# A change to a kernel

A Trainium2 kernel in Tile. Each change is traced through the code before it is run; then its result is given, and at the end why.

## The inputs

From the reference program:

~~~python
D_MODEL = 1024
BATCH = 1
SEQ = 256
DEPTH = 2
N_MIXERS = 2
N_HGRN_LAYERS = (DEPTH + N_MIXERS - 1) // N_MIXERS
N_CONV_LAYERS = DEPTH // N_MIXERS
HG_DK = 128
HG_HEADS = D_MODEL // HG_DK
HG_DV = D_MODEL // HG_HEADS
HG_CHUNK = 64
HG_STREAMS = 5
CONV_WIDTH = 3
CONV_STREAMS = 3
MOE_GROUPS = 4
MOE_EXPERTS_PER_GROUP = 8
MOE_EXPERTS = MOE_GROUPS * MOE_EXPERTS_PER_GROUP
MOE_TOPK = 2
MOE_D_EXPERT = D_MODEL // 2
MOE_BLOCK = 256
DN_ALPHA = (2.0 * DEPTH) ** 0.25
DN_BETA = (8.0 * DEPTH) ** -0.25
LN_EPS = 1e-5
RMS_EPS = 1e-6
kernel_name = 'hybrid_hgrn2_shortconv_hmoe_deepnorm_encoder'
_drawn_inputs = setup_inputs
def setup_inputs(seed: int = 0) -> dict:
    key = jax.random.key(seed)
    ks = jax.random.split(key, 18)
    d = D_MODEL
    def nrm(k, shape, scale):
        return jax.random.normal(k, shape, jnp.float32) * scale
    return {
        'x': nrm(ks[0], (BATCH, SEQ, d), 1.0),
        'hg_w_in': nrm(ks[1], (N_HGRN_LAYERS, d, HG_STREAMS * d), d ** -0.5),
        'hg_lb_logits': nrm(ks[2], (DEPTH, 2, HG_HEADS * HG_DK), 0.5),
        'hg_norm_w': 1.0 + nrm(ks[3], (N_HGRN_LAYERS, HG_DV), 0.02),
        'hg_w_out': nrm(ks[4], (N_HGRN_LAYERS, d, d), DN_BETA * d ** -0.5),
        'cv_w_in': nrm(ks[5], (N_CONV_LAYERS, d, CONV_STREAMS * d), d ** -0.5),
        'cv_w': nrm(ks[6], (N_CONV_LAYERS, CONV_WIDTH, d), CONV_WIDTH ** -0.5),
        'cv_w_out': nrm(ks[7], (N_CONV_LAYERS, d, d), DN_BETA * d ** -0.5),
        'ln_g': 1.0 + nrm(ks[8], (DEPTH, 2, d), 0.02),
        'ln_b': nrm(ks[9], (DEPTH, 2, d), 0.02),
        'moe_w_group': nrm(ks[10], (DEPTH, d, MOE_GROUPS), d ** -0.5),
        'moe_b_group': nrm(ks[11], (DEPTH, MOE_GROUPS), 0.01),
        'moe_w_expert': nrm(ks[12], (DEPTH, d, MOE_EXPERTS), d ** -0.5),
        'moe_b_expert': nrm(ks[13], (DEPTH, MOE_EXPERTS), 0.01),
        'moe_w_up': nrm(ks[14], (DEPTH, MOE_EXPERTS, d, 2 * MOE_D_EXPERT), d ** -0.5),
        'moe_w_down': nrm(ks[15], (DEPTH, MOE_EXPERTS, MOE_D_EXPERT, d), DN_BETA * MOE_D_EXPERT ** -0.5),
    }
def setup_inputs(seed=0):
    import zlib
    import numpy as np
    out = dict(_drawn_inputs(seed))
    spreads = {}
    factors = {'hg_norm_w': 16.927, 'moe_b_group': 8.0, 'moe_b_expert': 6.909}
    for name, (base, spread) in spreads.items():
        noise = np.random.default_rng([zlib.crc32(name.encode()), seed]).standard_normal(out[name].shape)
        drawn = base * np.exp(spread * noise) if base else spread * noise
        out[name] = __import__('jax').numpy.asarray(drawn.astype(out[name].dtype))
    for name, factor in factors.items():
        out[name] = (out[name] * factor).astype(out[name].dtype)
    return out
~~~

## The kernel

This version passes the check below. Parts that the changes do not touch are left out, as marked.

~~~python
from collections import deque
from contextlib import ExitStack
import concourse.bass as bass
import concourse.tile as tile
from concourse import mybir
from concourse._compat import with_exitstack
from concourse.masks import make_identity
F32 = mybir.dt.float32
F32R = mybir.dt.float32r
I32 = mybir.dt.int32
U8 = mybir.dt.uint8
AF = mybir.ActivationFunctionType
ALU = mybir.AluOpType
AX = mybir.AxisListType
P = 128
D = 1024
T = 256
NT = 2
KD = 8
H = 8
NE = 32
NG = 4
EG = 8
CAP = 32
ALPHA = 4.0 ** 0.25
LN_EPS = 1e-5
BIG = 1.5e38
FAR = 4096.0
RMS_EPS = 1e-6
# ... lines 30 to 55 left out
):
    nc = tc.nc
    act, dve, pool, pe = nc.scalar, nc.vector, nc.gpsimd, nc.tensor
    const = ctx.enter_context(tc.tile_pool(name="const", bufs=1))
    pers = ctx.enter_context(tc.tile_pool(name="pers", bufs=1))
    small = ctx.enter_context(tc.tile_pool(name="small", bufs=2))
    ring1 = ctx.enter_context(tc.tile_pool(name="ring1", bufs=R1))
    psum = ctx.enter_context(tc.tile_pool(name="psum", bufs=2, space=bass.MemoryType.PSUM))
    ctx.enter_context(tc.manual_schedule())
    def bank(tag, bufs=2):
        return psum.tile([P, 512], F32, name=tag, tag=tag, bufs=bufs)
    ring = deque([ring1] * R1)
    def load(src, parts=1, between=None, queue=nc.sync):
        w = ring[0].tile([P, 2048], F32, name="w")
        ring.rotate(-1)
        k = src.shape[1]
        n = k // parts
        for i in range(0, k, n):
            queue.dma_start(w.rearrange("p (k c) -> p k c", k=k)[:, i:i + n], src[:, i:i + n])
            if between and not i:
                between()
        return w
    def load_halves(srcs):
        ws = []
        for _ in srcs:
            ws.append(ring[0].tile([P, 2048], F32, name="w"))
            ring.rotate(-1)
        for f in range(2):
            for w, s in zip(ws, srcs):
                for j in range(2):
                    fs = slice(f * 512, f * 512 + 512)
                    nc.sync.dma_start(w.rearrange("p (j c) -> p j c", j=2)[:, j, fs], s[:, j, fs])
        yield ws
    def without(pool_):
        rest = [p for p in ring if p is not pool_]
        ring.clear()
        ring.extend(rest)
    def cols(w, c0):
        return w.rearrange("(k p) c -> p k c", p=P)[:, :, c0:c0 + 256]
    def rows(w, r0):
        return w[r0:r0 + 256].rearrange("(a p) f -> p a f", p=P)
    xa = pers.tile([P, NT, D], F32, name="xa")
    xb = pers.tile([P, NT, D], F32, name="xb")
    def load_x(f):
        for t in range(NT):
            fs = slice(f * 512, f * 512 + 512)
            nc.sync.dma_start(xa[:, t, fs], x[0, t * P:(t + 1) * P, fs])
    ident = const.tile([P, P], F32, name="ident")
    make_identity(nc, ident)
    def keep_warm(n, tag="sc"):
        ps = bank(tag)
        for _ in range(n):
            pe.matmul(ps[:, 0:P], ident, ident, start=True, stop=True)
    keep_warm(9)
    ones = const.tile([P, P], F32, name="ones")
    dve.memset(ones, 1.0)
    before = const.tile([P, P], F32, name="before")
    pool.affine_select(out=before, in_=ones, pattern=[[1, P]], compare_op=ALU.is_gt, fill=0.0,
                       base=0, channel_multiplier=-1)
    slot = const.tile([P, CAP], F32, name="slot")
    pool.iota(slot, pattern=[[1, CAP]], base=0, channel_multiplier=0, allow_small_or_imprecise_dtypes=True)
    rank4 = const.tile([P, NG], F32, name="rank4")
    pool.iota(rank4, pattern=[[-1, NG]], base=NG, channel_multiplier=0, allow_small_or_imprecise_dtypes=True)
    dve.scalar_tensor_tensor(before, ident, FAR, before, ALU.mult, ALU.add)
    far = const.tile([1, NT * NE], F32, name="far")
    dve.memset(far, -FAR)
    top = const.tile([P, NT, 8], F32, name="top")
    dve.memset(top, 2.0 * BIG)
    thr = const.tile([P, 7], F32, name="thr")
    pool.iota(thr, pattern=[[CAP, 7]], base=CAP, channel_multiplier=0, allow_small_or_imprecise_dtypes=True)
    mhalf = const.tile([P, 4], F32, name="mhalf")
    pool.memset(mhalf, -0.5)
    fold = const.tile([P, 36], F32, name="fold")
    dve.tensor_tensor(fold, ident[:, 0:36], ident[:, 64:100], ALU.add)
    warm = const.tile([P, 1], F32, name="warm")
    act.activation(warm, ones[:, 0:1], AF.Tanh)
    load_x(0)
    par = const.tile([P, P], F32, name="par")
# ... lines 134 to 136 left out
    parT = const.tile([P, 64], F32, name="parT")
    lnT = const.tile([P, 96], F32, name="lnT")
    def lng(i):
        return lnT[:, 8 * i:8 * i + 8]
    def lnb(i):
        return lnT[:, 32 + 8 * i:40 + 8 * i]
    lbl = parT[:, 0:32].rearrange("p (l n) -> p l n", l=2)
    convw = lnT[:, 64:88].rearrange("p (j k) -> p j k", j=3)
    nwh = const.tile([P, 1], F32, name="nwh")
    fa = const.tile([P, 16], F32, name="fa")
    fb = const.tile([P, 16], F32, name="fb")
    ka = const.tile([P, 16], F32, name="ka")
    kb = const.tile([P, 16], F32, name="kb")
    def parameters():
        pp = bank("sc")
        pe.transpose(pp[:, 0:64], par[0:64], ident[0:64, 0:64])
        act.copy(parT, pp[:, 0:64])
        dve.tensor_scalar(nwh, parT[:, 32:33], 0.5, None, ALU.mult)
        lb4 = const.tile([P, 4, 16], F32, name="lb4")
        dve.tensor_tensor(lb4[:, 0], lbl[:, 0], lbl[:, 1], ALU.max)
        for l in range(2):
            dve.tensor_tensor(lb4[:, 1 + l], lbl[:, l], lb4[:, 0], ALU.subtract)
        act.activation(lb4[:, 1:3], lb4[:, 1:3], AF.Exp)
        dve.tensor_tensor(lb4[:, 2], lb4[:, 1], lb4[:, 2], ALU.add)
        dve.reciprocal(lb4[:, 2], lb4[:, 2])
        dve.tensor_tensor(lb4[:, 1], lb4[:, 1], lb4[:, 2], ALU.mult)
        dve.tensor_tensor(lb4[:, 3], lb4[:, 1], lb4[:, 1], ALU.subtract)
        dve.tensor_scalar(fa, lb4[:, 3], -0.5, 0.5, ALU.mult, ALU.add)
        dve.tensor_tensor(fb, fa, lb4[:, 3], ALU.add)
        dve.tensor_scalar(ka, fa, -0.5, None, ALU.mult)
        dve.tensor_scalar(kb, fa, 0.5, None, ALU.mult)
    wr = const.tile([P, KD, 64], F32, name="wr")
    pool.memset(wr, 0.0)
    br = const.tile([1, 36], F32, name="br")
    cb = const.tile([P, 36], F32, name="cb")
    def load_norms():
        par = const.tile([P, P], F32, name="par")
        nc.sync.dma_start(par[0:32], ln_g.rearrange("l i (k p) -> (l i k) p", p=P))
        nc.sync.dma_start(par[32:64], ln_b.rearrange("l i (k p) -> (l i k) p", p=P))
        nc.sync.dma_start(par[64:88], cv_w[0].rearrange("j (k p) -> (j k) p", p=P))
        return par
    def turn_norms(par):
        pp = bank("sc")
        pe.transpose(pp[:, 0:88], par[0:88], ident[0:88, 0:88])
        act.copy(lnT[:, 0:88], pp[:, 0:88])
    def load_router(l):
        w, b = wr, br
        nc.sync.dma_start(w[:, :, 0:4], moe_w_group[l].rearrange("(k p) g -> p k g", p=P))
        nc.sync.dma_start(w[:, :, 4:36], moe_w_expert[l].rearrange("(k p) g -> p k g", p=P))
        nc.sync.dma_start(b[:, 0:4], moe_b_group[l:l + 1])
        nc.sync.dma_start(b[:, 4:36], moe_b_expert[l:l + 1])
    def router(l, wb):
        w, b = wr, br
        i = 2 * l
        sh = [P, KD, 64]
        wb = wb().rearrange("p (k n) -> p k n", k=KD)
        r = small.tile([P, 64], F32, name="wsum", bufs=1)
        dve.tensor_tensor(wb, w, lnb(i)[:, :, None].to_broadcast(sh), ALU.mult)
        dve.tensor_reduce(r, wb.rearrange("p k n -> p n k"), AX.X, ALU.add)
        yield
        ps = bank("sc")
        pe.matmul(ps[:, 0:36], ones, r[:, 0:36], start=True, stop=False)
        pe.matmul(ps[:, 0:36], ones[0:1, :], b, start=False, stop=True)
        act.copy(cb, ps[:, 0:36])
        dve.tensor_tensor(w, w, lng(i)[:, :, None].to_broadcast(sh), ALU.mult)
        r = small.tile([P, 64], F32, name="wsum", bufs=1)
        dve.tensor_reduce(r, w.rearrange("p k n -> p n k"), AX.X, ALU.add)
        yield
        ps = bank("sc")
        pe.matmul(ps[:, 0:64], ones, r, start=True, stop=True)
        yield
        r = small.tile([P, 64], F32, name="wsum", bufs=1)
        dve.tensor_scalar(r, ps[:, 0:64], -1.0 / D, None, ALU.mult)
        dve.tensor_tensor(w, w, r[:, None, :].to_broadcast(sh), ALU.add)
    def transpose_x(src, evac, together=1):
        for k0 in range(0, KD // 2, together):
            vs = [bank("oa", 4).rearrange("p (k t) -> p k t", k=2) for _ in range(together)]
            for t in range(NT):
                for n, v in enumerate(vs):
                    for a in range(2):
                        k = 2 * (k0 + n) + a
                        pe.transpose(v[:, a, t * P:(t + 1) * P], src[:, t, k * P:(k + 1) * P], ident)
            for n, v in enumerate(vs):
                evac(k0 + n, v)
                yield
    def split(hi, lo, src, eng=None):
        act.activation(hi, src, AF.Copy)
        (eng or dve).tensor_tensor(lo, src, hi.bitcast(F32), ALU.subtract)
    class Quarters:
        def __init__(self, pool_, srcs, last=(0, 1, 2, 3), first=False, ahead=4, between=None, lo_on=(0, 1, 0, 1)):
            self.pool, self.srcs, self.ahead = pool_, iter(srcs), ahead
            self.left, self.last, self.between, self.lo_on = len(srcs), last, between, lo_on
            self.todo, self.done = [], []
            self.first = first
        def emit(self):
            if not self.todo:
                s = next(self.srcs, None)
                if s is None:
                    return
                if self.first:
                    w = load(s, 4, self.between)
                else:
                    w = load(s)
                self.left -= 1
                order = range(4) if self.left else self.last
                self.todo = [(n, w[:, q * 512:(q + 1) * 512]) for n, q in enumerate(order)]
            q, w = self.todo.pop(0)
            hi = self.pool.tile([P, 512], F32R, name="whi", bufs=5)
            lo = self.pool.tile([P, 512], F32R, name="wlo", bufs=5)
            split(hi, lo, w, dve if self.first else (dve, pool)[self.lo_on[q]])
            self.done.append((hi, lo))
            if not self.todo:
                self.first = False
        def take(self):
            while len(self.done) < self.ahead + 1 and (n := len(self.done)) is not None:
                self.emit()
                if len(self.done) == n:
                    break
            return self.done.pop(0)
    def proj_w(ps, xtl, ws):
        xt, xl = xtl
        for q in range(4):
            hi, lo = ws.take()
            hv = hi.rearrange("p (k c) -> p k c", k=2)
            lv = lo.rearrange("p (k c) -> p k c", k=2)
            for m in range(2):
                o = ps[:, m * T:(m + 1) * T]
                cs = slice(m * P, (m + 1) * P)
                for j in range(2):
                    k = 2 * q + j
                    pe.matmul(o, hv[:, j, cs], xt[:, k], start=k == 0 and m == 0, stop=False, skip_group_check=True)
                    pe.matmul(o, hv[:, j, cs], xl[:, k], start=False, stop=False, skip_group_check=True)
                    pe.matmul(o, lv[:, j, cs], xt[:, k], start=False, stop=k == KD - 1, skip_group_check=True)
            yield
    def proj_x(ps, xtl, ws):
        xt, xl = xtl
        for q in range(4):
            hi, lo = ws.take()
            hv = hi.rearrange("p (k c) -> p k c", k=2)
            lv = lo.rearrange("p (k c) -> p k c", k=2)
            for t in range(NT):
                o = ps[:, t * 256:(t + 1) * 256]
                ts = slice(t * P, (t + 1) * P)
                for j in range(2):
                    k = 2 * q + j
                    pe.matmul(o, xt[:, k, ts], hv[:, j], start=k == 0 and t == 0, stop=False, skip_group_check=True)
                    pe.matmul(o, xt[:, k, ts], lv[:, j], start=False, stop=False, skip_group_check=True)
                    pe.matmul(o, xl[:, k, ts], hv[:, j], start=False, stop=k == KD - 1, skip_group_check=True)
            yield
    def run(g):
        for _ in g:
            pass
    def chain(*gens):
        for g in gens:
            yield from g
    class Side:
        def __init__(self, gen, n, d, due=0, first=None):
            self.gen, self.n, self.d, self.due, self.first = gen, n, d, due, first or (lambda: None)
        def weave(self, main, after=None):
            for i, _ in enumerate(main):
                self.first()
                self.due += self.n
                while self.due >= self.d:
                    self.due -= self.d
                    next(self.gen, None)
                if after:
                    after(i)
        def finish(self):
            run(self.gen)
    BY_BLOCK = ((0, 0), (0, 1), (1, 0), (1, 1))
    BY_HALF = ((0, 0), (1, 0), (0, 1), (1, 1))
    def out_proj(oa, c, mh, ml, ws):
        for a, f in BY_HALF if c == 3 else BY_BLOCK:
            hv, lv = ws.take()
            for t in range(NT):
                ts = slice(t * P, (t + 1) * P)
                o = oa[t][f]
                pe.matmul(o, mh[:, a, ts], hv, start=c == 0 and a == 0, stop=False)
                pe.matmul(o, mh[:, a, ts], lv, start=False, stop=False)
                pe.matmul(o, ml[:, a, ts], hv, start=False, stop=c == 3 and a == 1)
            yield
    def stat_tiles():
        return small.tile([P, NT, 2, 6], F32, name="st")
    def stats(st):
        mv = small.tile([P, NT, 2], F32, name="mv")
        rs = small.tile([P, NT], F32, name="rs")
        for t in range(NT):
            dve.bn_aggr(mv[:, t], st[:, t])
        pool.tensor_scalar(rs, mv[:, :, 1], LN_EPS, None, ALU.add)
        pool.tensor_tensor(rs, rs, mhalf[:, 0:NT], ALU.pow)
        return mv, rs
    def less_mean(mv, rs):
        nm = small.tile([P, NT], F32, name="nm")
        dve.scalar_tensor_tensor(nm, mv[:, :, 0], -1.0, rs, ALU.mult, ALU.mult)
        return nm
    def row_bcast(v, scale, f, dg):
        dg = dg.rearrange("p (k c) -> p k c", k=4)
        dve.scalar_tensor_tensor(dg, ident[:, None, :].to_broadcast([P, 4, P]), scale,
                                 v[:, 4 * f:4 * f + 4, None].to_broadcast([P, 4, P]), ALU.mult, ALU.mult)
        ps = bank("sc")
        pe.matmul(ps, ones, dg.rearrange("p k c -> p (k c)"), start=True, stop=True)
        return ps
    def finish_mixer(dst, src, oa, out):
        st = stat_tiles()
        for f in range(2):
            next(out)
            next(out)
            fs = slice(f * 512, f * 512 + 512)
            for t in range(NT):
                dve.scalar_tensor_tensor(dst[:, t, fs], src[:, t, fs], ALPHA, oa[t][f], ALU.mult, ALU.add)
            for t in range(NT):
                dve.bn_stats(st[:, t, f], dst[:, t, fs])
        run(out)
        return st
    def pools(left, name, n):
        return [left.enter_context(tc.tile_pool(name=f"{name}{k}", bufs=2, reuse_waits="tile")) for k in range(n)]
    KINDS = (64, 32, 16, 8, 4, 2, 1)
    def hgrn(src, left):
        w_in = hg_w_in[0]
        vam = left.enter_context(tc.tile_pool(name="vam", bufs=1))
        pm, px, pw, pj, pl = pools(left, "hg", 5)
        xtl = [p.tile([P, KD, T], F32R, name=n, bufs=1) for p, n in ((px, "xt"), (pl, "xl"))]
        rec = ExitStack()
        rc = rec.enter_context(tc.tile_pool(name="rec", bufs=2, side="right"))
        jj = rc.tile([P, P], I32, name="jj", tag="ks", bufs=1)
        ii = rc.tile([P, P], I32, name="ii", tag="kc")
        ge_ = rc.tile([P, P], I32, name="ge_", tag="tt2", bufs=1)
        lt_ = rc.tile([P, P], I32, name="lt_", tag="kc")
        def x_evac(k2, v):
            ks = slice(2 * k2, 2 * k2 + 2)
            split(xtl[0][:, ks], xtl[1][:, ks], v)
        def qf(b):
            return [cols(w_in, D * z + 256 * b) for z in range(3)]
        order = qf(0) + qf(1) + qf(2) + qf(3) + [cols(w_in, 3 * D + 256 * c) for c in range(4)]
        gs = [cols(w_in, 4 * D + 256 * c) for c in range(4)]
        order += gs + [rows(hg_w_out[0], 256 * c) for c in range(4)]
        ws = Quarters(pw, order, (0, 2, 1, 3), first=True, ahead=0,
                      between=lambda: load_x(1), lo_on=(1, 1, 0, 1))
        vv = vam.tile([P, NT, D], F32, name="vv")
        kmask = rc.tile([P, len(KINDS), P], U8, name="kmask", bufs=1)
        on = xb
        QK, later = {}, []
        def forget():
            if later:
                k, f, tv, n = later.pop(0)
                act.activation(f, tv, AF.Identity, bias=fb[:, n:n + 1], scale=fa[:, n:n + 1])
                (pool, dve)[n % 2].tensor_scalar(k, tv, ka[:, n:n + 1], kb[:, n:n + 1], ALU.mult, ALU.add)
        def project(b):
            ps = bank("pj")
            yield from proj_w(ps, xtl, ws)
            qq = rc.tile([P, 2, 2, T], F32, name="qq")
            kk = rc.tile([P, 2, 2, T], F32, name="kk")
            tt = rc.tile([P, 2, 2, T], F32, name="tt")
            QK[b] = qq, kk, tt
            th = pj.tile([P, 512], F32, name="th")
            act.activation(th, ps, AF.Tanh, scale=0.5)
            q0 = qq[:, 0].rearrange("p h t -> p (h t)")
            dve.scalar_tensor_tensor(q0, th, 1.0, ps, ALU.add, ALU.mult)
            for d in range(2):
                ps = bank("pj")
                yield from proj_w(ps, xtl, ws)
                th = pj.tile([P, 512], F32, name="th")
                act.activation(th, ps, AF.Tanh, scale=0.5)
                for h in range(2):
                    later.append((kk[:, d, h], tt[:, 1 - d, h], th[:, h * T:(h + 1) * T], 8 * d + 2 * b + h))
        ams = {}
        def firsts(kk, h):
            kc = rc.tile([P, 2, T], F32, name="kc")
            kb0 = kk[:, 0, 0, 0:1]
            act.copy(kc.rearrange("p hd (n s r) -> p (hd n) s r", s=2, r=h),
                     bass.AP(tensor=kb0.tensor, offset=kb0.offset,
                             ap=[kb0.ap[0], [2 * h, T // h], [2 * T + h, 2], [1, h]]))
            return kc
        def decay(b):
            qq, kk, tt = QK[b]
            while later:
                forget()
            am = vam.tile([P, 2, NT, T], F32, name="am", bufs=4)
            ams[b] = am
            dst = am.rearrange("p hd j (k i) -> p hd j k i", k=2)
            def diag(rows_, cs):
                base = am[rows_, 0, 0, cs]
                return bass.AP(tensor=base.tensor, offset=base.offset,
                               ap=[base.ap[0], [NT * T, 2], [T + P, NT], list(base.ap[-1])])
            def scores(ps, kv):
                for hd in range(2):
                    for j in range(NT):
                        o = (hd * NT + j) * P
                        js = slice(j * P, (j + 1) * P)
                        yield ps[:, o:o + P], kv[:, hd, js], hd, js
            ks = rc.tile([P, 2, T], F32, name="ks", bufs=1)
            dve.tensor_tensor(ks, kk[:, 0], kk[:, 1], ALU.add)
            ps = bank("oa", 4)
            for o, kx, hd, js in scores(ps, ks):
                pe.matmul(o, kx, qq[:, 0, hd, js], start=True, stop=True)
            act.copy(diag(slice(0, P), slice(0, P)), ps.rearrange("p (hd j i) -> p hd j i", hd=2, j=NT))
            dve.tensor_tensor(qq[:, 1], qq[:, 0], tt[:, 1], ALU.mult)
            dve.tensor_tensor(qq[:, 0], qq[:, 0], tt[:, 0], ALU.mult)
            kc = firsts(kk, 1)
            yield
            tcur = tt
            for h in (1, 2, 4, 8, 16, 32, 64, 128):
                ps = bank("oa", 4)
                v = ps.rearrange("p (hd j i) -> p hd j i", hd=2, j=NT)
                if h == 128:
                    for hd in range(2):
                        for j in range(NT):
                            pe.matmul(v[:, hd, j], kk[:, j, hd, j * P:j * P + P],
                                      qq[:, 1 - j, hd, (1 - j) * P:(1 - j) * P + P], start=True, stop=True)
                    for j in range(NT):
                        act.copy(dst[:, :, j, 1 - j], v[:, :, j])
                    return
                def both(a, hd, o):
                    base = a[:, 0, hd, o:o + 1]
                    return bass.AP(tensor=base.tensor, offset=base.offset,
                                   ap=[base.ap[0], [2 * h, (P if hd is not None else 4 * P) // (2 * h)],
                                       [2 * T + h, 2], [1, h]])
                for o, kx, hd, js in scores(ps, kc):
                    pe.matmul(o, kx, both(qq, hd, js.start), start=True, stop=True)
                nb = T // (2 * h)
                qv = qq.rearrange("p d hd (n s r) -> p d (hd n) s r", s=2, r=h)
                kv = kk.rearrange("p d hd (n s r) -> p d (hd n) s r", s=2, r=h)
                tv = tcur.rearrange("p d hd (n s) -> p d (hd n) s", s=2)
                def bc(d, s):
                    return tv[:, d, :, s:s + 1].to_broadcast([P, 2 * nb, h])
                dve.tensor_tensor(kv[:, 1, :, 1], kv[:, 1, :, 1], bc(0, 0), ALU.mult)
                dve.tensor_tensor(kv[:, 0, :, 0], kv[:, 0, :, 0], bc(1, 1), ALU.mult)
                if h < 64:
                    kc = firsts(kk, 2 * h)
                dve.tensor_tensor(qv[:, 1, :, 1], qv[:, 1, :, 1], bc(1, 0), ALU.mult)
                dve.tensor_tensor(qv[:, 0, :, 0], qv[:, 0, :, 0], bc(0, 1), ALU.mult)
                if h < 64:
                    tn = rc.tile([P, 2, 2, nb], F32, name=f"tt{2 * h}", bufs=1)
                    tf = tcur.rearrange("p d hd (n s) -> p (d hd n) s", s=2)
                    pool.tensor_tensor(tn.rearrange("p d hd n -> p (d hd n)"), tf[:, :, 0], tf[:, :, 1], ALU.mult)
                    tcur = tn
                if h == 64:
                    for s in range(2):
                        r = slice(s * 64, s * 64 + 64)
                        act.copy(diag(r, slice(64 - s * 64, P - s * 64)), v[r, :, :, 64 - s * 64:P - s * 64])
                else:
                    dve.copy_predicated(diag(slice(0, P), slice(0, P)),
                                        kmask[:, KINDS.index(h), None, None, :].to_broadcast([P, 2, NT, P]), v)
                yield
        def values(c):
            ps = bank("pj")
            yield from proj_x(ps, xtl, ws)
            act.copy(vv[:, :, 256 * c:256 * c + 256], ps.rearrange("p (t f) -> p t f", t=NT))
        def mix(b):
            am = ams[b]
            ps = bank("sc")
            v = ps.rearrange("p (t hd f) -> p t hd f", t=NT, hd=2)
            for t in range(NT):
                for hd in range(2):
                    cs = slice((2 * b + hd) * P, (2 * b + hd + 1) * P)
                    for j in range(NT):
                        pe.matmul(v[:, t, hd], am[:, hd, j, t * P:(t + 1) * P], vv[:, j, cs],
                                  start=j == 0, stop=j == NT - 1)
            ob = on[:, :, 256 * b:256 * b + 256].rearrange("p t (hd f) -> p t hd f", hd=2)
            act.copy(ob, v)
            sq = pj.tile([P, NT, 2, P], F32, name="sq", tag="th")
            act.activation(sq, v, AF.Square)
            yield
            ss = small.tile([P, NT, 2], F32, name="ss")
            dve.tensor_reduce(ss, sq, AX.X, ALU.add)
            pool.tensor_scalar(ss, ss, 1.0 / P, RMS_EPS, ALU.mult, ALU.add)
            pool.tensor_tensor(ss, ss, mhalf.rearrange("p (t hd) -> p t hd", t=NT), ALU.pow)
            yield
            yield
            dve.tensor_tensor(ob, ob, ss[:, :, :, None].to_broadcast([P, NT, 2, P]), ALU.mult)
            yield
        def masks():
            jj = rc.tile([P, P], I32, name="jj", tag="ks", bufs=1)
            ii = rc.tile([P, P], I32, name="ii", tag="kc")
            pool.iota(jj, pattern=[[0, P]], base=0, channel_multiplier=1)
            pool.iota(ii, pattern=[[1, P]], base=0, channel_multiplier=0)
            dve.tensor_tensor(jj, jj, ii, ALU.bitwise_xor)
            for n, h in enumerate(KINDS):
                ge_ = rc.tile([P, P], F32, name="ge_", tag="tt2", bufs=1)
                dve.tensor_scalar(ge_, jj, h, None, ALU.is_ge)
                dve.scalar_tensor_tensor(kmask[:, n], jj, 2 * h, ge_, ALU.is_lt, ALU.mult)
                yield
        def mix_some(i):
            if i >= 5:
                next(mixes)
        first = project(0)
        turns = transpose_x(src, x_evac)
        kinds = masks()
        next(turns)
        ws.emit()
        for _ in range(3):
            next(turns)
            next(first)
            ws.emit()
        ws.ahead = 4
        for n, _ in enumerate(first, 3):
            if n == 3:
                parameters()
            elif n:
                next(kinds, None)
        decays = Side(chain(*(decay(b) for b in range(4))), 2, 3, -4, forget)
        for b in range(1, 4):
            decays.weave(project(b))
        norms = load_norms()
        load_router(0)
        mixes = chain(*(mix(b) for b in range(4)))
        decays.n, decays.d = 3, 4
        decays.weave(chain(*(values(c) for c in range(4))), mix_some)
        turn_norms(norms)
        m, sgs = {}, {}
        def gated(c):
            ps = bank("pj")
            yield from proj_x(ps, xtl, ws)
            th = pj.tile([P, 512], F32, name="th")
            act.activation(th, ps, AF.Tanh, scale=0.5)
            sg = pj.tile([P, NT, 256], F32, name="sg", bufs=1)
            dve.scalar_tensor_tensor(sg.rearrange("p t f -> p (t f)"), th, 1.0, ps, ALU.add, ALU.mult)
            sgs[c] = sg
        def gate_mul(c):
            dve.tensor_tensor(sgs[c], sgs[c], on[:, :, 256 * c:256 * c + 256], ALU.mult)
        def gate_turn(c):
            ps = bank("sc")
            v = ps.rearrange("p (a t) -> p a t", a=2)
            for a in range(2):
                for t in range(NT):
                    pe.transpose(v[:, a, t * P:(t + 1) * P], sgs[c][:, t, a * P:(a + 1) * P], ident)
            mh = pm.tile([P, 2, T], F32R, name="mh", bufs=3)
            ml = pm.tile([P, 2, T], F32R, name="ml", bufs=3)
            act.activation(mh, v, AF.Copy, scale=nwh)
            dve.scalar_tensor_tensor(ml, v, nwh, mh.bitcast(F32), ALU.mult, ALU.subtract)
            m[c] = mh, ml
        routes = router(0, lambda: pj.tile([P, 512], F32, name="th"))
        def all_gates():
            for c in range(4):
                for n, _ in enumerate(gated(c)):
                    if n == 2 and c:
                        gate_turn(c - 1)
                    if c == 3 and n == 0:
                        next(routes)
                    yield
                gate_mul(c)
        decays.weave(all_gates(), lambda i: next(mixes, None))
        decays.finish()
        rec.close()
        oa = [[bank("oa", 4) for f in range(2)] for t in range(NT)]
        for c in range(3):
            for _ in out_proj(oa, c, *m[c], ws):
                next(routes, None)
            if c == 0:
                gate_turn(3)
        run(routes)
        return finish_mixer(xb, src, oa, out_proj(oa, 3, *m[3], ws))
    def conv(xs, dst, left, y, st):
        w_in = cv_w_in[0]
        cm, cx, cw, cv, cl = pools(left, "cv", 5)
        xtl = [p.tile([P, KD, T], F32R, name=n, bufs=1) for p, n in ((cx, "xt"), (cl, "xl"))]
        nc.scalar.dma_start(dst[:, 0], ln_g[0, 1:2].to_broadcast([P, D]))
        nc.scalar.dma_start(dst[:, 1], ln_b[0, 1:2].to_broadcast([P, D]))
        def x_evac(k2, v):
            xf = cv.tile([P, 2, T], F32, name="xf", tag="cg")
            for a in range(2):
                k = 2 * k2 + a
                act.activation(xf[:, a], v[:, a], AF.Identity, bias=lnb(1)[:, k:k + 1], scale=lng(1)[:, k:k + 1])
            hi, lo = (z[:, 2 * k2:2 * k2 + 2] for z in xtl)
            dve.tensor_copy(hi, xf)
            dve.tensor_tensor(lo, xf, hi.bitcast(F32), ALU.subtract)
        order = []
        for c in range(4):
            z = [cols(w_in, D * n + 256 * c) for n in (1, 2, 0)]
            if c:
                z.insert(3 if c == 3 else 1, rows(cv_w_out[0], 256 * (c - 1)))
            order += z
        ws = Quarters(cw, order + [rows(cv_w_out[0], 768)], (0, 2, 1, 3), first=True)
        mv, rs = stats(st)
        for _ in range(2):
            ws.emit()
        nm = less_mean(mv, rs)
        for t in range(NT):
            dve.tensor_scalar(xs[:, t, 0:512], y[t][0], mv[:, t, 0:1], rs[:, t:t + 1], ALU.subtract, ALU.mult)
            act.activation(xs[:, t, 512:1024], y[t][1], AF.Identity, bias=nm[:, t:t + 1], scale=rs[:, t:t + 1])
        for k2, _ in enumerate(transpose_x(xs, x_evac)):
            if k2 % 2:
                ws.emit()
        oa = [[bank("oa", 4) for f in range(2)] for t in range(NT)]
        m = {}
        for c in range(4):
            pc = bank("pj")
            run(proj_w(pc, xtl, ws))
            cg = cv.tile([P, 512], F32, name="cg")
            act.copy(cg, pc)
            if c in (1, 2):
                run(out_proj(oa, c - 1, *m[c - 1], ws))
            ph = bank("pj")
            run(proj_w(ph, xtl, ws))
            u = cm.tile([P, 2, T + 2], F32, name="u")
            pool.memset(u[:, :, 0:1], 0.0)
            pool.memset(u[:, :, T + 1:T + 2], 0.0)
            dve.tensor_tensor(u[:, :, 1:T + 1], cg.rearrange("p (a t) -> p a t", a=2),
                              ph.rearrange("p (a t) -> p a t", a=2), ALU.mult)
            y = cv.tile([P, 2, T], F32, name="y", bufs=1)
            for a in range(2):
                k = 2 * c + a
                act.activation(y[:, a], u[:, a, 0:T], AF.Copy, scale=convw[:, 0, k:k + 1])
                for j in (1, 2):
                    dve.scalar_tensor_tensor(y[:, a], u[:, a, j:j + T], convw[:, j, k:k + 1], y[:, a],
                                             ALU.mult, ALU.add)
            pb = bank("pj")
            run(proj_w(pb, xtl, ws))
            dve.tensor_tensor(y, y, pb.rearrange("p (a t) -> p a t", a=2), ALU.mult)
            mh = cm.tile([P, 2, T], F32R, name="mh")
            ml = cm.tile([P, 2, T], F32R, name="ml")
            split(mh, ml, y)
            m[c] = mh, ml
            if c < 2:
                pool.tensor_tensor(xs[:, c], xs[:, c], dst[:, 0], ALU.mult)
                pool.tensor_tensor(xs[:, c], xs[:, c], dst[:, 1], ALU.add)
        run(out_proj(oa, 2, *m[2], ws))
        return finish_mixer(dst, xs, oa, out_proj(oa, 3, *m[3], ws))
    def moe(l, xs, acc, left, st, order=None):
        i = 2 * l
        mo = left.enter_context(tc.tile_pool(name="mo", bufs=1, reuse_waits="tile"))
        r3 = left.enter_context(tc.tile_pool(name="ring3", bufs=R3, reuse_waits="tile"))
        if order:
            ring.clear()
            ring.extend(r3 if n == 3 else rings[n] for n in order)
        else:
            ring.extend([r3] * R3)
        yt = [mo.tile([P, 2, T], F32, name="yt", tag=g) for g in ("mth", "hT")]
        y4 = mo.tile([P, 4, T], F32, name="y4", tag="xy")
        yt += [y4[:, 0:2], y4[:, 2:4]]
        def y_evac(k2, v):
            act.copy(yt[k2], v)
        pz = bank("pj")
        def logits(k):
            r = slice(64 * (k % 2), 64 * (k % 2) + 64)
            pe.matmul(pz[r, 0:T], wr[:, k], yt[k // 2][:, k % 2], start=k < 2, stop=k >= KD - 2,
                      tile_position=(0, 64 * (k % 2)))
        mv, rs = stats(st)
        run(transpose_x(xs, y_evac, 2))
        for k in range(KD):
            logits(k)
        zc = mo.tile([P, T], F32, name="zc", tag="ogt")
        act.copy(zc, pz[:, 0:T])
        pl = bank("sc")
        lgp = pl[:, 0:72].rearrange("p (t n) -> p t n", t=NT)
        lg = mo.tile([P, NT, 36], F32, name="lg")
        for t in range(NT):
            pe.matmul(lgp[:, t], zc[:, t * P:(t + 1) * P], fold, start=True, stop=True)
        keep_warm(12, "pj")
        for t in range(NT):
            dve.scalar_tensor_tensor(lg[:, t], lgp[:, t], rs[:, t:t + 1], cb, ALU.mult, ALU.add)
        nm = less_mean(mv, rs)
        for t in range(NT):
            act.activation(xs[:, t], xs[:, t], AF.Identity, bias=nm[:, t:t + 1], scale=rs[:, t:t + 1])
        gl = lg[:, :, 0:NG]
        sc = mo.tile([P, NT, 8], F32, name="sc_")
        goh = mo.tile([P, NT, NG], F32, name="goh")
        ge = mo.tile([P, NT, NG], F32, name="ge")
        le = mo.tile([P, NT, NG, EG], F32, name="le")
        m8 = mo.tile([P, NT, 8], F32, name="m8")
        sel = mo.tile([P, NT, NE], F32, name="sel_")
        gate = mo.tile([P, NT, NE], F32, name="gate")
        pos = mo.tile([P, NT, NE], F32, name="pos")
        lev = le.rearrange("p t g e -> p t (g e)")
        def col(n, w=None):
            c = sc[:, :, n:n + 1]
            return c if w is None else c.to_broadcast([P, NT, w])
        dve.tensor_reduce(col(0), gl, AX.X, ALU.max)
        for t in range(NT):
# ... lines 706 to 720 left out
        pe.matmul(prv, before, sel, start=False, stop=False)
# ... lines 722 to 737 left out
        cx = mo.tile([P, 9 + 112], F32, name="cx")
        rounds = mo.tile([P, 1], I32, name="rounds")
        def count():
            pc = bank("sc")
            for t in range(NT):
                pe.matmul(pc[:, 0:NE], ones, sel[:, t], start=t == 0, stop=t == 1)
            dve.tensor_reduce(cx[:, 8:9], pc[:, 0:NE], AX.X, ALU.max)
            dve.tensor_scalar(cx[:, 0:7], thr, cx[:, 8:9], None, ALU.is_lt)
            dve.tensor_reduce(cx[:, 7:8], cx[:, 0:7], AX.X, ALU.add)
            dve.tensor_copy(rounds, cx[:, 7:8])
        def base():
            for f in range(2):
                fs = slice(f * 512, f * 512 + 512)
                dg = mo.tile([P, 512], F32, name="mth")
                g = row_bcast(lng(i), ALPHA, f, dg)
                for t in range(NT):
                    dve.tensor_tensor(acc[:, t, fs], xs[:, t, fs], g, ALU.mult)
                dg = mo.tile([P, 512], F32, name="mth")
                b = row_bcast(lnb(i), ALPHA, f, dg)
                for t in range(NT):
                    dve.tensor_tensor(acc[:, t, fs], acc[:, t, fs], b, ALU.add)
        def srcs(g):
            return [w[l, 4 * g + j:4 * g + j + 2, P * k:P * k + P].rearrange("j p f -> p j f")
                    for w, n in ((moe_w_up, 8), (moe_w_down, 4)) for k in range(n) for j in (0, 2)]
        def group(g, ws, *between, ranks=pos, last=False):
            es = slice(4 * g, 4 * g + 4)
            sh = [P, NT, 4, CAP]
            oh = mo.tile(sh, F32, name="oh")
# ... lines 766 to 770 left out
            xg = mo.tile([P, KD, P], F32, name="xg", tag="xy")
            pu = [bank("pj"), bank("pj")]
            def gather(kp):
                ps = bank("sc")
                v = ps[:, 0:256].rearrange("p (k s) -> p k s", k=2)
                for a in range(2):
                    k = 2 * kp + a
                    for t in range(NT):
                        pe.matmul(v[:, a], xs[:, t, k * P:(k + 1) * P], ohv[:, t], start=t == 0, stop=t == 1)
                for a in range(2):
                    k = 2 * kp + a
                    act.activation(xg[:, k], v[:, a], AF.Identity, bias=lnb(i)[:, k:k + 1], scale=lng(i)[:, k:k + 1])
            def experts(o, x, wv, f, first, last):
                for j in range(4):
                    r = slice(32 * j, 32 * j + 32)
                    pe.matmul(o[f][r], x[:, r], wv[j // 2][:, 1024 * (j % 2) + 512 * f:][:, 0:512],
                              start=first, stop=last, tile_position=(0, 32 * j))
            def up(kp):
                for k in range(2 * kp, 2 * kp + 2):
                    wv = next(ws), next(ws)
                    for f in range(2):
                        experts(pu, xg[:, k], wv, f, k == 0, k == KD - 1)
# ... lines 793 to 804 left out
            ogt = mo.tile([P, T], F32, name="ogt")
            act.copy(ogt, ps[:, 0:T])
            y = [[None, None], [None, None]]
            def take_up(f, tag):
                for t in range(NT):
                    y[t][f] = bank(tag, 4 if tag == "oa" else 2)
                    pe.matmul(y[t][f], ident, acc[:, t, f * 512:f * 512 + 512], start=True, stop=False)
# ... lines 812 to 814 left out
            th = mo.tile([P, 512], F32, name="mth")
# ... lines 816 to 821 left out
            hT = mo.tile([P, 4, P], F32, name="hT")
            act.copy(hT, ps.rearrange("p (n s) -> p n s", n=4))
            py = [bank("oa", 4), bank("oa", 4)]
            def down(wv, n, f):
                experts(py, hT[:, n], wv, f, n == 0, n == 3)
            yy = mo.tile([P, D], F32, name="yy", tag="xy")
# ... lines 828 to 861 left out
            return y, st
        def stream(ss, queue=nc.sync):
            for s in ss:
                yield load(s, queue=queue)
        group(0, stream(srcs(0)), gates, base, count, ranks=prv)
# ... lines 867 to 884 left out
        def rest():
            yield from ahead
            yield from stream(s3[len(ahead):])
        def last_gb():
            for n, v in enumerate((lng(3), lnb(3))):
                for f in range(2):
                    dg = mo.tile([P, 512], F32, name="mth")
                    act.copy(xs[:, n, f * 512:f * 512 + 512], row_bcast(v, 1.0, f, dg))
        for g in range(3, 8):
            extra = []
            if l == 0 and g == 3:
                extra = [lambda: run(router(1, lambda: mo.tile([P, 512], F32, name="mth")))]
# ... lines 897 to 906 left out
    rings = {1: ring1,
             2: ctx.enter_context(tc.tile_pool(name="ring2", bufs=R2, side="right", reuse_waits="tile")),
             4: ctx.enter_context(tc.tile_pool(name="ring4", bufs=R4, reuse_waits="tile"))}
# ... lines 910 to 928 left out
_INS = ['x', 'hg_w_in', 'hg_lb_logits', 'hg_norm_w', 'hg_w_out', 'cv_w_in', 'cv_w', 'cv_w_out', 'ln_g', 'ln_b',
        'moe_w_group', 'moe_b_group', 'moe_w_expert', 'moe_b_expert', 'moe_w_up', 'moe_w_down']
_OUTS = [((1, 256, 1024), 'float32')]
def kernel(**inputs):
# ... lines 933 to 937 left out
    for name in _INS:
        a = _np.ascontiguousarray(inputs[name])
        arrays[f"in_{name}_dram"] = a
        args.append(nc.dram_tensor(f"in_{name}_dram", a.shape, mybir.dt.from_np(a.dtype), kind="ExternalInput").ap())
    for i, (shape, dtype) in enumerate(_OUTS):
        args.append(nc.dram_tensor(f"out_{i}_dram", shape, mybir.dt.from_np(_np.dtype(dtype)),
# ... lines 944 to 949 left out
~~~

## The check

Each version is built for the chip and then run in the instruction-level simulator with its race detector on. The run must end, and the outputs must be finite and agree with the reference within bounds. A version can fail by a data race, a semaphore race, a deadlock, NaN or inf, wrong values, a read of memory that it has not written, or a refusal by the build. The simulator fills memory that was never written with NaN and refuses most reads of bytes that still belong to an earlier tile. Tile gives a tile its slot at its first write; tiles of one tag take their slots in the order in which the code first writes them, while other ready work may be reordered; a deadlock over slots is found when the kernel is built.

## Change 1, to the kernel above

~~~diff
--- before.py
+++ after.py
@@ -350,7 +350,7 @@
         return st
     def pools(left, name, n):
         return [left.enter_context(tc.tile_pool(name=f"{name}{k}", bufs=2, reuse_waits="tile")) for k in range(n)]
-    KINDS = (64, 32, 16, 8, 4, 2, 1)
+    KINDS = (32, 16, 8, 4, 2, 1)
     def hgrn(src, left):
         w_in = hg_w_in[0]
         vam = left.enter_context(tc.tile_pool(name="vam", bufs=1))
@@ -358,29 +358,26 @@
         xtl = [p.tile([P, KD, T], F32R, name=n, bufs=1) for p, n in ((px, "xt"), (pl, "xl"))]
         rec = ExitStack()
         rc = rec.enter_context(tc.tile_pool(name="rec", bufs=2, side="right"))
-        jj = rc.tile([P, P], I32, name="jj", tag="ks", bufs=1)
-        ii = rc.tile([P, P], I32, name="ii", tag="kc")
-        ge_ = rc.tile([P, P], I32, name="ge_", tag="tt2", bufs=1)
-        lt_ = rc.tile([P, P], I32, name="lt_", tag="kc")
         def x_evac(k2, v):
             ks = slice(2 * k2, 2 * k2 + 2)
             split(xtl[0][:, ks], xtl[1][:, ks], v)
         def qf(b):
             return [cols(w_in, D * z + 256 * b) for z in range(3)]
-        order = qf(0) + qf(1) + qf(2) + qf(3) + [cols(w_in, 3 * D + 256 * c) for c in range(4)]
+        vs = [cols(w_in, 3 * D + 256 * c) for c in range(4)]
         gs = [cols(w_in, 4 * D + 256 * c) for c in range(4)]
-        order += gs + [rows(hg_w_out[0], 256 * c) for c in range(4)]
+        order = qf(0) + vs[0:2] + qf(1) + vs[2:4] + qf(2) + gs[0:1] + qf(3) + gs[1:4]
+        order += [rows(hg_w_out[0], 256 * c) for c in range(4)]
         ws = Quarters(pw, order, (0, 2, 1, 3), first=True, ahead=0,
-                      between=lambda: load_x(1), lo_on=(1, 1, 0, 1))
+                      between=lambda: load_x(1), lo_on=(0, 0, 0, 0))
         vv = vam.tile([P, NT, D], F32, name="vv")
         kmask = rc.tile([P, len(KINDS), P], U8, name="kmask", bufs=1)
-        on = xb
+        og = xb
         QK, later = {}, []
         def forget():
             if later:
                 k, f, tv, n = later.pop(0)
                 act.activation(f, tv, AF.Identity, bias=fb[:, n:n + 1], scale=fa[:, n:n + 1])
-                (pool, dve)[n % 2].tensor_scalar(k, tv, ka[:, n:n + 1], kb[:, n:n + 1], ALU.mult, ALU.add)
+                act.activation(k, tv, AF.Identity, bias=kb[:, n:n + 1], scale=ka[:, n:n + 1])
         def project(b):
             ps = bank("pj")
             yield from proj_w(ps, xtl, ws)
@@ -454,17 +451,19 @@
                 for o, kx, hd, js in scores(ps, kc):
                     pe.matmul(o, kx, both(qq, hd, js.start), start=True, stop=True)
                 nb = T // (2 * h)
-                qv = qq.rearrange("p d hd (n s r) -> p d (hd n) s r", s=2, r=h)
-                kv = kk.rearrange("p d hd (n s r) -> p d (hd n) s r", s=2, r=h)
-                tv = tcur.rearrange("p d hd (n s) -> p d (hd n) s", s=2)
-                def bc(d, s):
-                    return tv[:, d, :, s:s + 1].to_broadcast([P, 2 * nb, h])
-                dve.tensor_tensor(kv[:, 1, :, 1], kv[:, 1, :, 1], bc(0, 0), ALU.mult)
-                dve.tensor_tensor(kv[:, 0, :, 0], kv[:, 0, :, 0], bc(1, 1), ALU.mult)
+                def diagonal(a):
+                    base = a[:, 0, 0, 0:1]
+                    return bass.AP(tensor=base.tensor, offset=base.offset,
+                                   ap=[base.ap[0], [2 * T + h, 2], [2 * h, 2 * nb], [1, h]])
+                def factors(d):
+                    base = tcur[:, 0, 0, 0:1]
+                    o, step = (1, 4 * nb - 1) if d else (4 * nb + 1, -4 * nb - 1)
+                    return bass.AP(tensor=base.tensor, offset=base.offset + o,
+                                   ap=[base.ap[0], [step, 2], [2, 2 * nb], [0, h]])
+                dve.tensor_tensor(diagonal(kk), diagonal(kk), factors(0), ALU.mult)
                 if h < 64:
                     kc = firsts(kk, 2 * h)
-                dve.tensor_tensor(qv[:, 1, :, 1], qv[:, 1, :, 1], bc(1, 0), ALU.mult)
-                dve.tensor_tensor(qv[:, 0, :, 0], qv[:, 0, :, 0], bc(0, 1), ALU.mult)
+                dve.tensor_tensor(diagonal(qq), diagonal(qq), factors(1), ALU.mult)
                 if h < 64:
                     tn = rc.tile([P, 2, 2, nb], F32, name=f"tt{2 * h}", bufs=1)
                     tf = tcur.rearrange("p d hd (n s) -> p (d hd n) s", s=2)
@@ -492,8 +491,6 @@
                     for j in range(NT):
                         pe.matmul(v[:, t, hd], am[:, hd, j, t * P:(t + 1) * P], vv[:, j, cs],
                                   start=j == 0, stop=j == NT - 1)
-            ob = on[:, :, 256 * b:256 * b + 256].rearrange("p t (hd f) -> p t hd f", hd=2)
-            act.copy(ob, v)
             sq = pj.tile([P, NT, 2, P], F32, name="sq", tag="th")
             act.activation(sq, v, AF.Square)
             yield
@@ -503,22 +500,46 @@
             pool.tensor_tensor(ss, ss, mhalf.rearrange("p (t hd) -> p t hd", t=NT), ALU.pow)
             yield
             yield
-            dve.tensor_tensor(ob, ob, ss[:, :, :, None].to_broadcast([P, NT, 2, P]), ALU.mult)
+            for t in range(NT):
+                for hd in range(2):
+                    o = og[:, t, (2 * b + hd) * P:(2 * b + hd + 1) * P]
+                    dve.scalar_tensor_tensor(o, v[:, t, hd], ss[:, t, hd:hd + 1], o, ALU.mult, ALU.mult)
+            yield
+            yield
+            gate_turn(b)
             yield
         def masks():
             jj = rc.tile([P, P], I32, name="jj", tag="ks", bufs=1)
             ii = rc.tile([P, P], I32, name="ii", tag="kc")
+            ub = rc.tile([P, P], U8, name="ub", tag="tt2", bufs=1)
             pool.iota(jj, pattern=[[0, P]], base=0, channel_multiplier=1)
             pool.iota(ii, pattern=[[1, P]], base=0, channel_multiplier=0)
             dve.tensor_tensor(jj, jj, ii, ALU.bitwise_xor)
+            yield
+            dve.tensor_copy(ub, jj)
             for n, h in enumerate(KINDS):
-                ge_ = rc.tile([P, P], F32, name="ge_", tag="tt2", bufs=1)
-                dve.tensor_scalar(ge_, jj, h, None, ALU.is_ge)
-                dve.scalar_tensor_tensor(kmask[:, n], jj, 2 * h, ge_, ALU.is_lt, ALU.mult)
+                dve.tensor_scalar(kmask[:, n], ub, h, None, ALU.bitwise_and)
                 yield
-        def mix_some(i):
-            if i >= 5:
-                next(mixes)
+        m = {}
+        def gated(c):
+            ps = bank("pj")
+            yield from proj_x(ps, xtl, ws)
+            th = pj.tile([P, 512], F32, name="th")
+            act.activation(th, ps, AF.Tanh, scale=0.5)
+            dve.scalar_tensor_tensor(og[:, :, 256 * c:256 * c + 256], th.rearrange("p (t f) -> p t f", t=NT), 1.0,
+                                     ps.rearrange("p (t f) -> p t f", t=NT), ALU.add, ALU.mult)
+        def gate_turn(c):
+            ps = bank("sc")
+            v = ps.rearrange("p (a t) -> p a t", a=2)
+            for a in range(2):
+                k = 2 * c + a
+                for t in range(NT):
+                    pe.transpose(v[:, a, t * P:(t + 1) * P], og[:, t, k * P:(k + 1) * P], ident)
+            mh = pm.tile([P, 2, T], F32R, name="mh", bufs=3)
+            ml = pm.tile([P, 2, T], F32R, name="ml", bufs=3)
+            act.activation(mh, v, AF.Copy, scale=nwh)
+            dve.scalar_tensor_tensor(ml, v, nwh, mh.bitcast(F32), ALU.mult, ALU.subtract)
+            m[c] = mh, ml
         first = project(0)
         turns = transpose_x(src, x_evac)
         kinds = masks()
@@ -534,56 +555,29 @@
                 parameters()
             elif n:
                 next(kinds, None)
-        decays = Side(chain(*(decay(b) for b in range(4))), 2, 3, -4, forget)
-        for b in range(1, 4):
-            decays.weave(project(b))
+        mixes = [mix(b) for b in range(4)]
+        later_mixes = chain(*mixes[:3])
+        def stage(b, quarters, main, after=None):
+            side = Side(decay(b), 9, quarters, 0, forget)
+            side.weave(main, after)
+            side.finish()
+        stage(0, 20, chain(values(0), values(1), project(1)))
         norms = load_norms()
         load_router(0)
-        mixes = chain(*(mix(b) for b in range(4)))
-        decays.n, decays.d = 3, 4
-        decays.weave(chain(*(values(c) for c in range(4))), mix_some)
+        stage(1, 20, chain(values(2), values(3), project(2)))
         turn_norms(norms)
-        m, sgs = {}, {}
-        def gated(c):
-            ps = bank("pj")
-            yield from proj_x(ps, xtl, ws)
-            th = pj.tile([P, 512], F32, name="th")
-            act.activation(th, ps, AF.Tanh, scale=0.5)
-            sg = pj.tile([P, NT, 256], F32, name="sg", bufs=1)
-            dve.scalar_tensor_tensor(sg.rearrange("p t f -> p (t f)"), th, 1.0, ps, ALU.add, ALU.mult)
-            sgs[c] = sg
-        def gate_mul(c):
-            dve.tensor_tensor(sgs[c], sgs[c], on[:, :, 256 * c:256 * c + 256], ALU.mult)
-        def gate_turn(c):
-            ps = bank("sc")
-            v = ps.rearrange("p (a t) -> p a t", a=2)
-            for a in range(2):
-                for t in range(NT):
-                    pe.transpose(v[:, a, t * P:(t + 1) * P], sgs[c][:, t, a * P:(a + 1) * P], ident)
-            mh = pm.tile([P, 2, T], F32R, name="mh", bufs=3)
-            ml = pm.tile([P, 2, T], F32R, name="ml", bufs=3)
-            act.activation(mh, v, AF.Copy, scale=nwh)
-            dve.scalar_tensor_tensor(ml, v, nwh, mh.bitcast(F32), ALU.mult, ALU.subtract)
-            m[c] = mh, ml
+        stage(2, 16, chain(gated(0), project(3)), lambda i: i >= 6 and next(later_mixes, None))
         routes = router(0, lambda: pj.tile([P, 512], F32, name="th"))
-        def all_gates():
-            for c in range(4):
-                for n, _ in enumerate(gated(c)):
-                    if n == 2 and c:
-                        gate_turn(c - 1)
-                    if c == 3 and n == 0:
-                        next(routes)
-                    yield
-                gate_mul(c)
-        decays.weave(all_gates(), lambda i: next(mixes, None))
-        decays.finish()
+        stage(3, 12, chain(gated(1), gated(2), gated(3)), lambda i: i >= 4 and next(later_mixes, None))
         rec.close()
         oa = [[bank("oa", 4) for f in range(2)] for t in range(NT)]
         for c in range(3):
             for _ in out_proj(oa, c, *m[c], ws):
-                next(routes, None)
-            if c == 0:
-                gate_turn(3)
+                next(later_mixes, None)
+                next(mixes[3], None)
+                if c:
+                    next(routes, None)
+        run(mixes[3])
         run(routes)
         return finish_mixer(xb, src, oa, out_proj(oa, 3, *m[3], ws))
     def conv(xs, dst, left, y, st):
~~~

### Trace

1. Diff inventory, in order.
 - `KINDS` loses 64, so `kmask` has 6 planes.
 - Unused `jj`, `ii`, `ge_` and `lt_` tiles at the head of `hgrn` go.
 - `order` is interleaved, and `lo_on` becomes all `dve`.
 - `on` becomes `og` (both are `xb`).
 - `forget` puts both affine maps on `act`.
 - Pairs of `tensor_tensor` on `kk` and `qq` become one each, with hand-built APs.
 - `mix` keeps its "sc" bank `v` over yields, multiplies into `og` and calls `gate_turn`.
 - `masks` builds masks by `bitwise_and` on a U8 tile `ub` (tag "tt2").
 - `gated` writes `og` directly, and `sg` goes.
 - Scheduling becomes `stage(0..3)`, with `later_mixes` and `mixes[3]`.

2. Weight order. Consumers run project(0); values(0), values(1), project(1); values(2), values(3), project(2); gated(0), project(3); gated(1..3); out_proj. `order` is qf(0), vs[0:2], qf(1), vs[2:4], qf(2), gs[0:1], qf(3), gs[1:4], rows. Every `ws.take()` meets its own matrix.

3. Are the masks complete and equivalent? `masks` has 1 + 6 yields. `enumerate(first, 3)` gives n = 3..11; n = 3 runs `parameters`, and n = 4..11 gives 8 calls. Seven are needed, so all six planes are written. The XOR is 0..127 and fits U8. A plane for h now also selects entries with higher bits set, but levels run h = 1, 2, ... upwards, so the highest set bit writes last. h = 64 is written by `act.copy`, which needs no mask. The immediate of `bitwise_and` is an integer on an integer tile; the Trainium skill (DVE scalar operands, raw-bit mode) says bitwise ops take an immediate as a raw pattern. How the builder encodes it is not printed, so a small risk stays.

4. Do the APs name the same elements? `kk` strides are d: 2T, hd: T. `diagonal` starts at d=0, s=0 and steps 2T+h to d=1, s=1; 2·nb blocks of 2h cover both heads. `tcur` has d stride 4·nb. Old factors for `kk` were bc(1,1) at d=0 and bc(0,0) at d=1. `factors(0)` starts at 4nb+1 and steps -(4nb+1) to 0, which matches. `factors(1)` starts at 1, which is bc(0,1), and steps 4nb-1 to 4nb, which is bc(1,0). For h=1, nb=128, the offsets are 513, 0 and 1, 512. All are inside the tile, and dim 0 alone carries partitions.

5. Does each decay finish, and are its inputs ready? `decay` has 8 yields, and the ninth `next` returns. `Side(decay(b), 9, quarters)` gives nine calls over 20, 20, 16 or 12 trips, and `side.finish()` closes it. At stage start `project(b)` has ended, and `while later: forget()` makes its `kk` and `tt` before use. vv block b is written by values(0), values(1) in stage 0 and values(2), values(3) in stage 1, before mix(0).

6. Can the two "sc" slots deadlock? `v` of a mix is written in its call 1 and last read in call 4. `gate_turn` takes a bank in call 6. The next mix begins at call 7. `turn_norms` runs between stages 1 and 2, before any mix. With `mixes[3]`, calls 1 to 4 fall in c=0 while `routes` waits for `if c`. The tag therefore holds at most one long-lived bank beside short ones, and no third allocation precedes a release. This closes.

7. Does "th" (2 buffers) deadlock in stage 2? sq0 is taken at i=6 and reduced at i=7. th of the q part comes before i=8, and th for d=0 before i=12. sq1 is taken at i=12 and reduced at i=13, while `forget` drains d=0 at i=12 and 13. The last th comes after i=15, with earlier ones already read. No cycle appears.

8. Who writes `og` block b before mix(b) multiplies it? The calls of `later_mixes` have to be counted. One `mix` is: Y1 after `sq`; Y2 and Y3 after the `pow`; then `dve.scalar_tensor_tensor(o, v[:, t, hd], ss[:, t, hd:hd + 1], o, ALU.mult, ALU.mult)`; Y4, Y5; `gate_turn(b)`; Y6. That is six yields, with the multiply executed in call 4.

9. Stage 2's main is `chain(gated(0), project(3))`: 4 + 12 = 16 yields, i = 0..15. `lambda i: i >= 6` gives ten calls.
 - i = 6..11 are mix(0) calls 1..6. The multiply falls at i=9. gated(0) wrote og columns 0:256 on resuming after i=3, so block 0 is sound.
 - i = 12 ends mix(0) and runs mix(1) to Y1; i = 13 reaches Y2; i = 14 reaches Y3.
 - i = 15 runs mix(1)'s multiply, with `o = og[:, t, (2 + hd) * P:...]`, columns 256 to 511.

10. Has anything written those columns? gated(1) appears only in `stage(3, 12, chain(gated(1), gated(2), gated(3)), ...)`, after stage 2. `og = xb`; `load_x` fills `xa` alone. The old `act.copy(ob, v)` into `on`, which initialised the block, is removed. gated(0) wrote only columns 0:256. Lines 897 to 906 with the call of `hgrn` are left out, but no printed line fills `xb` earlier. The multiply on i=15 therefore reads never-written SBUF, and DVE program order fixes it before gated(1)'s write on the same queue.

11. What would follow? In stage 3, gated(1)'s write after its fourth yield replaces block 1 whole, without the mix product; `gate_turn(1)` at call 12 (i=5) then transposes gate values alone. So even with initialised bytes the result would be wrong in block 1. mix(2) starts at call 13 (i=6) and multiplies at call 16 (i=9), after gated(2)'s write, which comes on resuming past i=7, so block 2 is sound. mix(3) multiplies after stage 3, so it is sound as well.

12. Remaining: `m` has 3 buffers. m[3] is made at mix(3)'s call 6 within c=1, after all reads of m[0] are issued in c=0. `v` is the single PSUM tensor of the new multiply, and `v` in `gate_turn` is as before. These close.

13. Weighing: step 10 is certain on every schedule, because generator counting fixes program order. The wrong values of step 11 come later, and the NaN written on the way is itself a product of the same read. No build cycle or space growth was found ahead of it. The forecast is a read of unwritten memory in `xb` columns 256:512 by mix(1), with NaN reporting as the nearest alternative.

Verdict before the run: it reads memory that it has not written, or goes out of bounds (chance of passing: 4 in 100).

### Result

The version read memory that it had not written, or went out of bounds.

~~~text
RuntimeError: Attempt to read data for sbuf tensor xb_73 (id: 7) accessed memory that's uninitialized
~~~

## Trying a fix

Step 10 found this fault: `xb_73` is `og`, and mix(1) multiplies into columns 256 to 511 at i=15 of stage 2, before gated(1) fills them in stage 3. The repair must hold back that tenth call of `later_mixes`; stopping stage 2 at nine keeps the interleaving and `og` as the accumulator.

~~~diff
--- before.py
+++ after.py
@@ -567,5 +567,5 @@
         stage(1, 20, chain(values(2), values(3), project(2)))
         turn_norms(norms)
-        stage(2, 16, chain(gated(0), project(3)), lambda i: i >= 6 and next(later_mixes, None))
+        stage(2, 16, chain(gated(0), project(3)), lambda i: 6 <= i < 15 and next(later_mixes, None))
         routes = router(0, lambda: pj.tile([P, 512], F32, name="th"))
         stage(3, 12, chain(gated(1), gated(2), gated(3)), lambda i: i >= 4 and next(later_mixes, None))
~~~

Stage 2 now ends at mix(1)'s third yield. Stage 3's i=4 runs its multiply, just after gated(1)'s write; mix(2) multiplies at i=10, after gated(2)'s write before i=8. Its `gate_turn` slips to the first trip of out_proj c=0, before m[2] is needed. One "sc" bank stays held between the stages, with no rival for both slots. The left risk is a second fault in the masks or hand-built patterns that the first one hid. Chance of passing: 84 in 100.

The patched version passed the check.

The run confirms that nine calls in stage 2 keep mix(1)'s multiply behind gated(1)'s write; the patched version was not run on a chip. The patch cures the fault by moving one call and changes no instruction. The held call moves from i=15 of stage 2 to i=4 of stage 3, and each call of `later_mixes` after it comes one trip later. By the same count, `i >= 7` would also leave nine calls in stage 2 and so put the multiply behind the write; that form was not run. The pass does not show how tight the slots are.

## Why change 1 failed

The rule that decides is written before read: an in-place multiply needs its block filled by an instruction issued earlier. It comes from the code and the message, which does not name the reading instruction; that follows from the code. Before the change, each mix filled its own block with `act.copy(ob, v)`, so its own multiply needed no other generator to fill that block; the call count mattered there for `gate_mul(c)`, which had to come after mix(c). A chip would be harmed (not run): the block would end without the mix product.

The trace in hindsight. The forecast was right. Steps 8 to 10 decided it, and their counts hold when recounted. Step 11's second effect has the same cause and is absent from the patched version, where mix(1) multiplies at i=4 of stage 3. Step 10 leaned on the left-out lines around the `hgrn` call for `xb` having no earlier writer; the message settles that for the bytes read. Step 3's doubt about the `bitwise_and` immediate is eased by the patched version, which keeps that line and passed. The mask and AP lines of steps 3 and 4 stand in it unchanged. The slot findings of steps 6 and 7 are borne out by the failing version itself, which got past the build, where a deadlock over slots is found; the patched version shifts the calls by one and passed too.

To carry over. When an initialising copy is replaced by an in-place multiply into a buffer filled by another generator, count the yields of both generators and check, for each block, that the fill is issued before the multiply, especially where one `chain` spans two stages.
